# A change to a kernel

A Trainium2 kernel in Tile. Each change is traced through the code before it is run; then its result is given, and at the end why.

## The inputs

From the reference program:

~~~python
D_MODEL = 1024
BATCH = 1
SEQ = 512
DEPTH = 2
EPS = 1e-6
D_FF = 2816
Q_BLOCK = 128
NUM_BUCKETS = 32
MAX_DISTANCE = 1024
ROPE_THETA = 10000.0
NEG_BIG = -1e30
DIFF_HEADS = 4
DIFF_QK_DIM = 32
DIFF_V_DIM = 64
DIL_HEADS = 6
DIL_HEAD_DIM = 64
DIL_PATTERNS = ((128, 1), (512, 4), (2048, 16))
MLA_HEADS = 6
MLA_Q_RANK = 256
MLA_KV_RANK = 128
MLA_NOPE_DIM = 64
MLA_ROPE_DIM = 32
MLA_V_DIM = 64
DIFF_WIDTH = DIFF_HEADS * DIFF_V_DIM
DIL_WIDTH = DIL_HEADS * DIL_HEAD_DIM
MLA_WIDTH = MLA_HEADS * MLA_V_DIM
MIX_WIDTH = DIFF_WIDTH + DIL_WIDTH + MLA_WIDTH
BIAS_HEADS = DIFF_HEADS + DIL_HEADS
IN_SIZES = (DIFF_HEADS * 2 * DIFF_QK_DIM, DIFF_HEADS * 2 * DIFF_QK_DIM, DIFF_WIDTH,
            DIL_WIDTH, DIL_WIDTH, DIL_WIDTH,
            MLA_Q_RANK, MLA_KV_RANK + MLA_ROPE_DIM)
IN_WIDTH = sum(IN_SIZES)
kernel_name = 'hybrid_parallel_diff_dilated_mla_encoder'
_drawn_inputs = setup_inputs
def setup_inputs(seed: int = 0) -> dict:
    key = jax.random.key(seed)
    keys = iter(jax.random.split(key, 32))
    L = DEPTH
    def w(shape, fan_in):
        return jax.random.normal(next(keys), shape, jnp.float32) * fan_in ** -0.5
    def g(shape):
        return 1.0 + 0.05 * jax.random.normal(next(keys), shape, jnp.float32)
    return {
        'x': jax.random.normal(next(keys), (BATCH, SEQ, D_MODEL), jnp.float32),
        'rel_bias': 0.5 * jax.random.normal(next(keys), (NUM_BUCKETS, BIAS_HEADS), jnp.float32),
        'ffn1_norm': g((L, D_MODEL)),
        'ffn1_wg': w((L, D_MODEL, D_FF), D_MODEL),
        'ffn1_wu': w((L, D_MODEL, D_FF), D_MODEL),
        'ffn1_wd': w((L, D_FF, D_MODEL), D_FF),
        'mix_norm': g((L, D_MODEL)),
        'w_in': w((L, D_MODEL, IN_WIDTH), D_MODEL),
        'diff_q_norm': g((L, DIFF_QK_DIM)),
        'diff_k_norm': g((L, DIFF_QK_DIM)),
        'diff_lambda': 0.1 * jax.random.normal(next(keys), (L, 4, DIFF_QK_DIM), jnp.float32),
        'diff_subln': g((L, DIFF_V_DIM)),
        'dil_q_norm': g((L, DIL_HEAD_DIM)),
        'dil_k_norm': g((L, DIL_HEAD_DIM)),
        'mla_q_norm': g((L, MLA_Q_RANK)),
        'mla_q_up': w((L, MLA_Q_RANK, MLA_HEADS * (MLA_NOPE_DIM + MLA_ROPE_DIM)), MLA_Q_RANK),
        'mla_kv_norm': g((L, MLA_KV_RANK)),
        'mla_kv_up': w((L, MLA_KV_RANK, MLA_HEADS * (MLA_NOPE_DIM + MLA_V_DIM)), MLA_KV_RANK),
        'mla_qn': g((L, MLA_NOPE_DIM + MLA_ROPE_DIM)),
        'mla_kn': g((L, MLA_NOPE_DIM + MLA_ROPE_DIM)),
        'w_o': w((L, MIX_WIDTH, D_MODEL), MIX_WIDTH),
        'ffn2_norm': g((L, D_MODEL)),
        'ffn2_wg': w((L, D_MODEL, D_FF), D_MODEL),
        'ffn2_wu': w((L, D_MODEL, D_FF), D_MODEL),
        'ffn2_wd': w((L, D_FF, D_MODEL), D_FF),
    }
def setup_inputs(seed=0):
    import zlib
    import numpy as np
    out = dict(_drawn_inputs(seed))
    spreads = {}
    factors = {'diff_q_norm': 2.886,
     'dil_q_norm': 8.0,
     'dil_k_norm': 8.0,
     'mla_q_norm': 8.0,
     'mla_kv_norm': 7.051,
     'mla_qn': 8.0,
     'mla_kn': 8.0}
    for name, (base, spread) in spreads.items():
        noise = np.random.default_rng([zlib.crc32(name.encode()), seed]).standard_normal(out[name].shape)
        drawn = base * np.exp(spread * noise) if base else spread * noise
        out[name] = __import__('jax').numpy.asarray(drawn.astype(out[name].dtype))
    for name, factor in factors.items():
        out[name] = (out[name] * factor).astype(out[name].dtype)
    return out
~~~

## The kernel

This version passes the check below.

~~~python
import math
from contextlib import ExitStack
import numpy as np
import concourse.bass as bass
import concourse.tile as tile
from concourse import mybir
from concourse.masks import make_identity
from concourse._compat import with_exitstack
F32 = mybir.dt.float32
F32R = mybir.dt.float32r
AF = mybir.ActivationFunctionType
ALU = mybir.AluOpType
AX = mybir.AxisListType
PSUM = bass.MemoryType.PSUM
DRAM = bass.MemoryType.DRAM
P = 128
D = 1024
S = 512
L = 2
FF = 2816
KD = D // P
NT = S // P
EPS = 1e-6
BIG = 3.0e38
DIFF_H, DIL_H, MLA_H = 4, 6, 6
HEADS = DIFF_H + DIL_H
C_DQ, C_DV, C_LQ, C_LV, C_MQ = 0, 512, 768, 1536, 1920
LAG_T, LAG_AV, PREP = 2, 3, 1
FF_GROUPS = (4, 4, 4, 4, 4, 2)
@with_exitstack
def encoder_kernel(ctx: ExitStack, tc, T: dict, out):
    nc = tc.nc
    cp = ctx.enter_context(tc.tile_pool(name="cp", bufs=1))
    sb = ctx.enter_context(tc.tile_pool(name="sb", bufs=1))
    ps = ctx.enter_context(tc.tile_pool(name="ps", bufs=2, space=PSUM))
    dr = ctx.enter_context(tc.tile_pool(name="dr", bufs=1, space=DRAM))
    uid = [0]
    def nm(s):
        uid[0] += 1
        return f"{s}_{uid[0]}"
    def bank(tag):
        return ps.tile([P, 512], F32, tag=tag, bufs=PS_BUFS[tag], name=nm("ps" + tag))
    def t2k(tag, bufs, dt=F32, shape=(P, 512)):
        return sb.tile(list(shape), dt, tag=tag, bufs=bufs, name=nm(tag))
    def small(tag, shape, bufs=3):
        return sb.tile(list(shape), F32, tag=tag, bufs=bufs, name=nm(tag))
    PS_BUFS = {"A": 2, "B": 2, "C": 1, "D": 2, "E": 1}
    N_XG, N_A, N_PT, N_RAW, N_W, N_QK = 16, 6, 2, 2, 4, 8
    def split(hi, lo, src, scale=None):
        if scale is None:
            nc.scalar.activation(hi, src, AF.Copy)
            nc.vector.tensor_tensor(out=lo, in0=src, in1=hi.bitcast(F32), op=ALU.subtract)
        else:
            nc.scalar.activation(hi, src, AF.Copy, scale=scale)
            nc.vector.scalar_tensor_tensor(
                out=lo, in0=src, scalar=scale, in1=hi.bitcast(F32), op0=ALU.mult, op1=ALU.subtract
            )
    def mm3(o, a, b):
        n = len(a)
        for i in range(n):
            (ah, al), (bh, bl) = a[i], b[i]
            nc.tensor.matmul(o, ah, bh, start=(i == 0), stop=False)
            nc.tensor.matmul(o, ah, bl, start=False, stop=False)
            nc.tensor.matmul(o, al, bh, start=False, stop=(i == n - 1))
    ident = cp.tile([P, P], F32, name="ident")
    make_identity(nc, ident)
    ones = cp.tile([P, P], F32, name="ones")
    nc.vector.memset(ones, 1.0)
    nhalf = cp.tile([P, 64], F32, name="nhalf")
    nc.gpsimd.memset(nhalf, -0.5)
    def rstd(dst, ssq, n, cols):
        nc.vector.tensor_scalar(dst, ssq, 1.0 / n, EPS, op0=ALU.mult, op1=ALU.add)
        nc.gpsimd.tensor_tensor(out=dst, in0=dst, in1=nhalf[:, :cols], op=ALU.pow)
    xtok = []
    for t in range(NT):
        xt_ = sb.tile([P, D], F32, tag="whi", bufs=N_W, name=nm("xtok"))
        nc.sync.dma_start(xt_, T["x"][0, t * P:(t + 1) * P, :])
        xtok.append(xt_)
    grow = sb.tile([P, P], F32, tag="zn", bufs=3, name="grow")
    nc.vector.memset(grow, 1.0)
    G_COL = {}
    r0 = 0
    for name in ("ffn1_norm", "mix_norm", "ffn2_norm", "mla_q_norm", "mla_kv_norm"):
        n = T[name].shape[1] // P
        nc.scalar.dma_start(grow[r0:r0 + L * n, :], T[name].rearrange("l (k p) -> (l k) p", p=P))
        G_COL[name] = (r0, n)
        r0 += L * n
    for name, rep, w in (("diff_q_norm", 3, 32), ("diff_k_norm", 3, 32), ("dil_q_norm", 2, 64),
                         ("dil_k_norm", 2, 64), ("mla_qn", 1, 64), ("mla_kn", 1, 64)):
        for j in range(rep):
            nc.scalar.dma_start(grow[r0:r0 + L, j * w:(j + 1) * w], T[name][:, 0:w])
        G_COL[name] = (r0, 1)
        r0 += L
    gT = cp.tile([P, P], F32, name="gT")
    pg = bank("D")
    nc.tensor.transpose(pg[:, :P], grow, ident)
    nc.vector.tensor_copy(gT, pg[:, :P])
    def gcol(name, l, k=0):
        a, n = G_COL[name]
        c = a + l * n + k
        return gT[:, c:c + 1]
    for name, sc in (("diff_q_norm", 32 ** -0.5), ("dil_q_norm", 64 ** -0.5), ("mla_qn", 96 ** -0.5)):
        a, _ = G_COL[name]
        nc.vector.tensor_scalar(gT[:, a:a + L], gT[:, a:a + L], sc, None, op0=ALU.mult)
    xT = [cp.tile([P, S], F32, name=f"xT{k}") for k in range(KD)]
    for k in range(KD):
        px = bank("ABCD"[k % 4])
        for t in range(NT):
            nc.tensor.transpose(px[:, t * P:(t + 1) * P], xtok[t][:, k * P:(k + 1) * P], ident)
        nc.vector.tensor_copy(xT[k], px)
    def norm_operand(name, l):
        xg, sq = [], None
        for k in range(KD):
            h = t2k("xg", N_XG, F32R)
            lo = t2k("xg", N_XG, F32R)
            split(h, lo, xT[k], gcol(name, l, k))
            xg.append((h, lo))
            s_ = t2k("qk", N_QK)
            nc.scalar.activation(s_, xT[k], AF.Square)
            if k == 0:
                sq = t2k("o", 3)
                nc.gpsimd.tensor_copy(sq, s_)
            else:
                nc.gpsimd.tensor_tensor(out=sq, in0=sq, in1=s_, op=ALU.add)
        pst = bank("C")
        for t in range(NT):
            nc.tensor.matmul(pst[:, t:t + 1], sq[:, t * P:(t + 1) * P], ones[:, 0:1], start=True, stop=True)
        r = small("r", [P, NT], 2)
        rstd(r, pst[:, 0:NT], D, NT)
        return xg, r
    def row_bcast(r):
        dg = t2k("qk", N_QK)
        for t in range(NT):
            nc.vector.tensor_scalar(dg[:, t * P:(t + 1) * P], ident, r[:, t:t + 1], None, op0=ALU.mult)
        pb = bank("E")
        nc.tensor.matmul(pb, ones, dg, start=True, stop=True)
        rb = t2k("o", 3)
        nc.vector.tensor_copy(rb, pb)
        return rb
    def wload(src, shape):
        raw = sb.tile(list(shape), F32, tag="raw", bufs=N_RAW, name=nm("raw"))
        nc.sync.dma_start(raw, src)
        return raw
    def wsplit(src, shape):
        h = sb.tile(list(shape), F32R, tag="whi", bufs=N_W, name=nm("whi"))
        lo = sb.tile(list(shape), F32R, tag="wlo", bufs=N_W, name=nm("wlo"))
        split(h, lo, src)
        return h, lo
    def ffn(l, pre, last):
        xg, r = norm_operand(pre + "_norm", l)
        rb = row_bcast(r)
        wg = T[pre + "_wg"][l].rearrange("(k p) c -> p k c", p=P)
        wu = T[pre + "_wu"][l].rearrange("(k p) c -> p k c", p=P)
        wd = T[pre + "_wd"][l].rearrange("(j p) c -> p j c", p=P)
        m0 = 0
        for gi, gn in enumerate(FF_GROUPS):
            aT = []
            for m in range(m0, m0 + gn, 2):
                cols = slice(m * P, (m + 2) * P)
                rg = wload(wg[:, :, cols], [P, KD, 2 * P])
                ru = wload(wu[:, :, cols], [P, KD, 2 * P])
                for i in range(2):
                    c = slice(i * P, (i + 1) * P)
                    gh, gl = wsplit(rg[:, :, c], [P, KD, P])
                    pG = bank("A")
                    mm3(pG, [(gh[:, k, :], gl[:, k, :]) for k in range(KD)], xg)
                    uh, ul = wsplit(ru[:, :, c], [P, KD, P])
                    pU = bank("B")
                    mm3(pU, [(uh[:, k, :], ul[:, k, :]) for k in range(KD)], xg)
                    tg = t2k("qk", N_QK)
                    nc.vector.tensor_tensor(out=tg, in0=pG, in1=rb, op=ALU.mult)
                    sg = t2k("qk", N_QK)
                    nc.scalar.activation(sg, tg, AF.Silu)
                    tu = t2k("qk", N_QK)
                    nc.vector.tensor_tensor(out=tu, in0=pU, in1=rb, op=ALU.mult)
                    nc.vector.tensor_tensor(out=tu, in0=tu, in1=sg, op=ALU.mult)
                    ah = t2k("a", N_A, F32R)
                    al = t2k("a", N_A, F32R) if len(aT) < 2 else t2k("pt", N_PT, F32R)
                    split(ah, al, tu)
                    aT.append((ah, al))
            for dp in range(KD // 2):
                rw = wload(wd[:, m0:m0 + gn, 2 * dp * P:2 * (dp + 1) * P], [P, gn, 2 * P])
                for i in range(2):
                    d = 2 * dp + i
                    dh, dl = wsplit(rw[:, :, i * P:(i + 1) * P], [P, gn, P])
                    pY = bank("D")
                    mm3(pY, [(dh[:, j, :], dl[:, j, :]) for j in range(gn)], aT)
                    nc.vector.scalar_tensor_tensor(
                        out=xT[d], in0=pY, scalar=0.5, in1=xT[d], op0=ALU.mult, op1=ALU.add
                    )
                    if last and gi == len(FF_GROUPS) - 1:
                        store_out(d)
            m0 += gn
    def store_out(d):
        po = bank("C")
        for t in range(NT):
            nc.tensor.transpose(po[:, t * P:(t + 1) * P], xT[d][:, t * P:(t + 1) * P], ident)
        o = t2k("qk", N_QK)
        nc.vector.tensor_copy(o, po)
        nc.scalar.dma_start(
            out[0, :, d * P:(d + 1) * P].rearrange("(t p) c -> p t c", p=P),
            o.rearrange("p (t c) -> p t c", t=NT),
        )
    rb33 = cp.tile([33, HEADS], F32, name="rb33")
    nc.vector.memset(rb33, 0.0)
    nc.vector.memset(rb33[32:33, DIFF_H:HEADS], 1.0)
    nc.scalar.dma_start(rb33[0:32, :], T["rel_bias"])
    oh = sb.tile([33, 1024], F32, tag="raw", bufs=N_RAW, name="oh")
    nc.scalar.dma_start(oh, T["c_onehot"])
    vec = sb.tile([HEADS, 1024], F32, tag="wlo", bufs=N_W, name="vec")
    for j in range(2):
        pv = bank("C")
        nc.tensor.matmul(pv[:HEADS, :], rb33, oh[:, j * 512:(j + 1) * 512], start=True, stop=True)
        nc.vector.tensor_copy(vec[:, j * 512:(j + 1) * 512], pv[:HEADS, :])
    dvec = dr.tile([HEADS, 1024], F32, name="dvec")
    nc.scalar.dma_start(dvec, vec)
    drep = [dr.tile([P, 1024], F32, name=f"drep{h}") for h in range(HEADS)]
    for h in range(HEADS):
        nc.scalar.dma_start(drep[h], dvec[h:h + 1, :].to_broadcast([P, 1024]))
    def toeplitz(h):
        b = sb.tile([P, 896], F32, tag="toe", bufs=2, name=nm("toe"))
        nc.scalar.dma_start(b, bass.AP(drep[h].tensor, drep[h].offset + 127, [[1023, P], [1, 896]]))
        return b
    lamb = sb.tile([P, L, 4, 32], F32, tag="zn", bufs=3, name="lamb")
    nc.scalar.dma_start(lamb, T["diff_lambda"][None, :, :, :].to_broadcast([P, L, 4, 32]))
    lpr = sb.tile([P, L, 2, 32], F32, tag="zn", bufs=3, name="lpr")
    nc.vector.tensor_tensor(out=lpr, in0=lamb[:, :, 0::2, :], in1=lamb[:, :, 1::2, :], op=ALU.mult)
    ldot = cp.tile([P, L, 2], F32, name="ldot")
    nc.vector.tensor_reduce(out=ldot, in_=lpr, axis=AX.X, op=ALU.add)
    lexp = cp.tile([P, L, 2], F32, name="lexp")
    nc.scalar.activation(lexp, ldot, AF.Exp)
    nlam = cp.tile([P, L], F32, name="nlam")
    nc.vector.tensor_tensor(out=nlam, in0=lexp[:, :, 1], in1=lexp[:, :, 0], op=ALU.subtract)
    subg = cp.tile([P, L, 64], F32, name="subg")
    nc.scalar.dma_start(subg, T["diff_subln"][None, :, :].to_broadcast([P, L, 64]))
    for l in range(L):
        li = 0.8 - 0.6 * math.exp(-0.3 * (l + 1))
        nc.vector.tensor_scalar(nlam[:, l:l + 1], nlam[:, l:l + 1], -li, None, op0=ALU.add)
        nc.vector.tensor_scalar(subg[:, l, :], subg[:, l, :], 1.0 - li, None, op0=ALU.mult)
    cs = sb.tile([P, NT, 2, 16], F32, tag="zn", bufs=3, name="cs")
    nc.scalar.dma_start(cs, T["c_rope"].rearrange("(t p) a c -> p t a c", p=P))
    ropeC, ropeS = {}, {}
    for nme in ("mla_qn", "mla_kn"):
        gr = sb.tile([P, L, 32], F32, tag="zn", bufs=3, name=nm("gr"))
        nc.scalar.dma_start(gr, T[nme][None, :, 64:96].to_broadcast([P, L, 32]))
        for l in range(L):
            c_ = cp.tile([P, NT, 2, 16], F32, name=nm("rc"))
            s_ = cp.tile([P, NT, 2, 16], F32, name=nm("rs"))
            for a in range(2):
                g_ = gr[:, l, None, a * 16:(a + 1) * 16].to_broadcast([P, NT, 16])
                nc.vector.tensor_tensor(out=c_[:, :, a, :], in0=cs[:, :, 0, :], in1=g_, op=ALU.mult)
                g_ = gr[:, l, None, (1 - a) * 16:(2 - a) * 16].to_broadcast([P, NT, 16])
                nc.vector.tensor_tensor(out=s_[:, :, a, :], in0=cs[:, :, 1, :], in1=g_, op=ALU.mult)
            nc.vector.tensor_scalar(s_[:, :, 0, :], s_[:, :, 0, :], -1.0, None, op0=ALU.mult)
            ropeC[nme, l], ropeS[nme, l] = c_, s_
    def mixer(l):
        xg, r = norm_operand("mix_norm", l)
        win = T["w_in"][l].rearrange("(k p) c -> p k c", p=P)
        def project(c0, n, dst):
            wl_ = []
            def load():
                raw = wload(win[:, :, c0:c0 + n], [P, KD, n])
                for hh in range(2):
                    h, lo = wsplit(raw[:, hh * 4:(hh + 1) * 4, :], [P, 4, n])
                    wl_.extend((h[:, k, :], lo[:, k, :]) for k in range(4))
            def piece(t):
                if t == 0:
                    load()
                pp = bank("A")
                tk = slice(t * P, (t + 1) * P)
                mm3(pp[:, :n], [(a[:, tk], b[:, tk]) for a, b in xg], wl_)
                nc.scalar.activation(dst(t), pp[:, :n], AF.Copy, scale=r[:, t:t + 1])
            return [lambda t=t: piece(t) for t in range(NT)]
        def group_ssq(z, a0, ng, w, rs):
            def piece(t):
                s_ = sb.tile([P, ng, w], F32, tag="zsq", bufs=1, name=nm("zsq"))
                nc.scalar.activation(s_.rearrange("p g d -> p (g d)"), z[:, t, a0 * w:(a0 + ng) * w], AF.Square)
                nc.vector.tensor_reduce(out=rs[:, t, :], in_=s_, axis=AX.X, op=ALU.add)
            return [lambda t=t: piece(t) for t in range(NT)]
        def flat_rstd(rs, w):
            rf = rs.rearrange("p t g -> p (t g)")
            rstd(rf, rf, w, rf.shape[-1])
        def transpose4(zsel, rows, tag="C"):
            pt = bank(tag)
            for t in range(NT):
                nc.tensor.transpose(pt[:rows, t * P:(t + 1) * P], zsel(t), ident)
            return pt
        mixT = []
        def close_pair(o):
            pt = transpose4(lambda t: o[:, t, :], P)
            h = t2k("xg", N_XG, F32R)
            lo = t2k("xg", N_XG, F32R)
            split(h, lo, pt)
            mixT.append((h, lo))
        def norm_heads(z, g, w, rsg, rep):
            zn = sb.tile([P, NT, rep, w], F32, tag="zn", bufs=3, name=nm("zn"))
            for rp in range(rep):
                nc.gpsimd.tensor_tensor(
                    out=zn[:, :, rp, :], in0=z[:, :, g * w:(g + 1) * w],
                    in1=rsg.to_broadcast([P, NT, w]), op=ALU.mult,
                )
            return zn
        class Head:
            bias = None
            maps = 1
            toe = None
        zd = sb.tile([P, NT, 512], F32, tag="zd", bufs=1, name=nm("zd"))
        rsd = [small("rsd", [P, NT, 8], 2) for _ in range(2)]
        for j in range(2):
            for f in project(256 * j, 256, lambda t: zd[:, t, 256 * j:256 * (j + 1)]):
                f()
            for f in group_ssq(zd, 8 * j, 8, 32, rsd[j]):
                f()
            flat_rstd(rsd[j], 32)
        vd = sb.tile([P, NT, 256], F32, tag="v1", bufs=1, name=nm("vd"))
        for f in project(C_DV, 256, lambda t: vd[:, t, :]):
            f()
        o_cur = {}
        def pair_of(key, h):
            if h % 2 == 0:
                o_cur[key] = sb.tile([P, NT, P], F32, tag="o", bufs=3, name=nm("o"))
            return o_cur[key]
        def diff_head(h):
            hd = Head()
            hd.maps = 2
            hd.bias = h
            qk = {}
            def prep(c, j):
                g = 2 * h + c
                gname = ("diff_q_norm", "diff_k_norm")[j]
                zn = norm_heads(zd, j * 8 + g, 32, rsd[j][:, :, g:g + 1], 3)
                pt = transpose4(lambda t: zn[:, t].rearrange("p a b -> p (a b)"), 96)
                qt = t2k("qk", N_QK, F32R)
                gc = gcol(gname, l)
                nc.scalar.activation(qt[:96], pt[:96], AF.Copy, scale=gc[:96])
                b0 = 64 if j == 0 else 32
                sl = slice(b0, b0 + 32)
                nc.vector.scalar_tensor_tensor(
                    out=qt[sl], in0=pt[sl], scalar=gc[sl], in1=qt[sl].bitcast(F32),
                    op0=ALU.mult, op1=ALU.subtract,
                )
                qk[c, j] = qt
            hd.prep = [lambda c=c, j=j: prep(c, j) for c in range(2) for j in range(2)]
            def score(c, t, pS):
                nc.tensor.matmul(pS, qk[c, 0][:96, t * P:(t + 1) * P], qk[c, 1][:96, :], start=True, stop=True)
            hd.score = score
            hd.v = lambda kt: vd[:, kt, h * 64:(h + 1) * 64]
            def done(av, inv):
                o = pair_of("d", h)
                w = small("dw", [P, NT, 64], 1)
                nc.vector.tensor_tensor(out=w, in0=av, in1=inv, op=ALU.mult)
                w2 = small("dw2", [P, NT, 64], 1)
                nc.scalar.activation(w2, w, AF.Square)
                rr = small("drr", [P, NT], 2)
                nc.vector.tensor_reduce(out=rr, in_=w2, axis=AX.X, op=ALU.add)
                rstd(rr, rr, 64, NT)
                nc.vector.tensor_tensor(out=w, in0=w, in1=rr[:, :, None].to_broadcast([P, NT, 64]), op=ALU.mult)
                nc.vector.tensor_tensor(
                    out=o[:, :, (h % 2) * 64:(h % 2) * 64 + 64], in0=w,
                    in1=subg[:, l, None, :].to_broadcast([P, NT, 64]), op=ALU.mult,
                )
                if h % 2 == 1:
                    late.append(lambda: close_pair(o))
            hd.done = done
            return hd
        zl = sb.tile([P, NT, 768], F32, tag="zl", bufs=1, name=nm("zl"))
        vl = sb.tile([P, NT, 384], F32, tag="v2", bufs=1, name=nm("vl"))
        rsl = [small("rsl", [P, NT, 6], 2) for _ in range(2)]
        fill = []
        for j in range(3):
            fill += project(C_LQ + 256 * j, 256, lambda t, j=j: zl[:, t, 256 * j:256 * (j + 1)])
            if j:
                fill += group_ssq(zl, 6 * (j - 1), 6, 64, rsl[j - 1])
                fill.append(lambda j=j: flat_rstd(rsl[j - 1], 64))
        for j in range(2):
            fill += project(C_LV + 192 * j, 192, lambda t, j=j: vl[:, t, 192 * j:192 * (j + 1)])
        def scaled_out(key, h):
            def done(av, inv):
                o = pair_of(key, h)
                nc.vector.tensor_tensor(out=o[:, :, (h % 2) * 64:(h % 2) * 64 + 64], in0=av, in1=inv, op=ALU.mult)
                if h % 2 == 1:
                    late.append(lambda: close_pair(o))
            return done
        def dil_head(h):
            hd = Head()
            hd.bias = DIFF_H + h
            qk = {}
            def prep(j):
                zn = norm_heads(zl, j * 6 + h, 64, rsl[j][:, :, h:h + 1], 2)
                pt = transpose4(lambda t: zn[:, t].rearrange("p a b -> p (a b)"), P, "CA"[j])
                gc = gcol(("dil_q_norm", "dil_k_norm")[j], l)
                hi = t2k("qk", N_QK, F32R)
                if j == 0:
                    nc.scalar.activation(hi, pt, AF.Copy, scale=gc)
                    nc.vector.scalar_tensor_tensor(
                        out=hi[64:], in0=pt[64:], scalar=gc[64:], in1=hi[64:].bitcast(F32),
                        op0=ALU.mult, op1=ALU.subtract,
                    )
                    qk[0] = hi
                else:
                    lo = t2k("qk", N_QK, F32R)
                    split(hi, lo, pt, gc)
                    qk[1], qk[2] = hi, lo
            hd.prep = [lambda j=j: prep(j) for j in range(2)]
            def score(c, t, pS):
                q = qk[0][:, t * P:(t + 1) * P]
                nc.tensor.matmul(pS, q, qk[1], start=True, stop=False)
                nc.tensor.matmul(pS, q, qk[2], start=False, stop=True)
            hd.score = score
            hd.v = lambda kt: vl[:, kt, h * 64:(h + 1) * 64]
            hd.done = scaled_out("l", h)
            return hd
        zm = sb.tile([P, NT, 416], F32, tag="zm", bufs=1, name=nm("zm"))
        for j in range(2):
            fill += project(C_MQ + 208 * j, 208, lambda t, j=j: zm[:, t, 208 * j:208 * (j + 1)])
        st = small("mst", [P, 3, NT], 1)
        rqc = small("rqc", [P, 2, NT], 1)
        lat = []
        def lat_stats():
            for t in range(NT):
                for i, (a, b) in enumerate(((0, 256), (256, 384), (384, 416))):
                    s_ = sb.tile([P, 256], F32, tag="zsq", bufs=1, name=nm("zsq"))
                    nc.scalar.activation(s_[:, :b - a], zm[:, t, a:b], AF.Square, accum_out=st[:, i, t:t + 1])
            for i, n in enumerate((256, 128)):
                nc.vector.tensor_scalar(rqc[:, i, :], st[:, i, :], 1.0 / n, EPS, op0=ALU.mult, op1=ALU.add)
            rqcf = rqc.rearrange("p a t -> p (a t)")
            nc.gpsimd.tensor_tensor(out=rqcf, in0=rqcf, in1=nhalf[:, :2 * NT], op=ALU.pow)
        def lat_operand(j):
            pt = transpose4(lambda t: zm[:, t, j * P:(j + 1) * P], P)
            hi = t2k("xg", N_XG, F32R)
            lo = t2k("xg", N_XG, F32R)
            split(hi, lo, pt, gcol("mla_q_norm", l, j) if j < 2 else gcol("mla_kv_norm", l))
            lat.append((hi, lo))
        fill.append(lat_stats)
        fill += [lambda j=j: lat_operand(j) for j in range(3)]
        zq = sb.tile([P, NT, MLA_H, 96], F32, tag="zq", bufs=1, name=nm("zq"))
        vm = sb.tile([P, NT, 384], F32, tag="v1", bufs=1, name=nm("vm"))
        zk = sb.tile([P, NT, MLA_H, 64], F32, tag="zd", bufs=1, name=nm("zk"))
        rq = [small("rsq", [P, NT, 3], 2) for _ in range(2)]
        rk = small("rsk", [P, NT, MLA_H], 1)
        def q_up():
            raw = wload(T["mla_q_up"][l].rearrange("(k p) c -> p k c", p=P), [P, 2, 576])
            for j in range(2):
                h_, l_ = wsplit(raw[:, :, 288 * j:288 * (j + 1)], [P, 2, 288])
                for t in range(NT):
                    tk = slice(t * P, (t + 1) * P)
                    pp = bank("A")
                    mm3(pp[:, :288], [(lat[k][0][:, tk], lat[k][1][:, tk]) for k in range(2)],
                        [(h_[:, k, :], l_[:, k, :]) for k in range(2)])
                    nc.scalar.activation(
                        zq[:, t, 3 * j:3 * j + 3, :].rearrange("p a b -> p (a b)"), pp[:, :288], AF.Copy,
                        scale=rqc[:, 0, t:t + 1],
                    )
        def kv_up():
            raw = wload(T["mla_kv_up"][l], [P, 768])
            for j in range(2):
                h_, l_ = wsplit(raw[:, 384 * j:384 * (j + 1)], [P, 384])
                for t in range(NT):
                    tk = slice(t * P, (t + 1) * P)
                    pp = bank("A")
                    mm3(pp[:, :384], [(lat[2][0][:, tk], lat[2][1][:, tk])], [(h_, l_)])
                    p3 = pp[:, :384].rearrange("p (h c) -> p h c", h=3)
                    nc.scalar.activation(
                        zk[:, t, 3 * j:3 * j + 3, :], p3[:, :, 0:64], AF.Copy, scale=rqc[:, 1, t:t + 1]
                    )
                    nc.vector.tensor_scalar(
                        vm[:, t, 192 * j:192 * (j + 1)].rearrange("p (h c) -> p h c", h=3), p3[:, :, 64:128],
                        rqc[:, 1, t:t + 1], None, op0=ALU.mult,
                    )
        def k_ssq():
            for t in range(NT):
                s_ = sb.tile([P, MLA_H, 64], F32, tag="zsq", bufs=1, name=nm("zsq"))
                nc.scalar.activation(s_, zk[:, t], AF.Square)
                nc.vector.tensor_reduce(out=rk[:, t, :], in_=s_, axis=AX.X, op=ALU.add)
            nc.vector.tensor_tensor(
                out=rk, in0=rk, in1=st[:, 2, :][:, :, None].to_broadcast([P, NT, MLA_H]), op=ALU.add
            )
            flat_rstd(rk, 96)
        kr = small("kr", [P, NT, 32], 1)
        kr2 = small("kr2", [P, NT, 32], 1)
        def rotary():
            c_, s_ = ropeC["mla_kn", l], ropeS["mla_kn", l]
            for a in range(2):
                nc.vector.tensor_tensor(
                    out=kr2[:, :, 16 * a:16 * a + 16], in0=zm[:, :, 400 - 16 * a:416 - 16 * a], in1=s_[:, :, a, :],
                    op=ALU.mult,
                )
            nc.vector.tensor_tensor(
                out=kr, in0=zm[:, :, 384:416], in1=c_.rearrange("p t a c -> p t (a c)"), op=ALU.mult
            )
            nc.vector.tensor_tensor(out=kr, in0=kr, in1=kr2, op=ALU.add)
            c_, s_ = ropeC["mla_qn", l], ropeS["mla_qn", l]
            rot = sb.tile([P, NT, MLA_H, 32], F32, tag="toe", bufs=2, name=nm("rot"))
            for a in range(2):
                nc.vector.tensor_tensor(
                    out=rot[:, :, :, 16 * a:16 * a + 16], in0=zq[:, :, :, 80 - 16 * a:96 - 16 * a],
                    in1=s_[:, :, None, a, :].to_broadcast([P, NT, MLA_H, 16]), op=ALU.mult,
                )
            for a in range(2):
                qs = zq[:, :, :, 64 + 16 * a:80 + 16 * a]
                nc.vector.tensor_tensor(
                    out=qs, in0=qs, in1=c_[:, :, None, a, :].to_broadcast([P, NT, MLA_H, 16]), op=ALU.mult
                )
            nc.vector.tensor_tensor(out=zq[:, :, :, 64:96], in0=zq[:, :, :, 64:96], in1=rot, op=ALU.add)
        fill += [q_up, kv_up]
        for j in range(2):
            fill += group_ssq(zq.rearrange("p t h c -> p t (h c)"), 3 * j, 3, 96, rq[j])
            fill.append(lambda j=j: flat_rstd(rq[j], 96))
        fill += [k_ssq, rotary]
        def mla_head(h):
            hd = Head()
            qk = {}
            def prep(j):
                zn = sb.tile([P, NT, 96], F32, tag="zn", bufs=3, name=nm("zn"))
                if j == 0:
                    nc.gpsimd.tensor_tensor(
                        out=zn, in0=zq[:, :, h, :], in1=rq[h // 3][:, :, h % 3:h % 3 + 1].to_broadcast([P, NT, 96]),
                        op=ALU.mult,
                    )
                else:
                    nc.gpsimd.tensor_tensor(
                        out=zn[:, :, 0:64], in0=zk[:, :, h, :],
                        in1=rk[:, :, h:h + 1].to_broadcast([P, NT, 64]), op=ALU.mult,
                    )
                    nc.gpsimd.tensor_tensor(
                        out=zn[:, :, 64:96], in0=kr, in1=rk[:, :, h:h + 1].to_broadcast([P, NT, 32]), op=ALU.mult
                    )
                pt = transpose4(lambda t: zn[:, t, :], 96, "CA"[j])
                hi = t2k("qk", N_QK, F32R)
                lo = t2k("qk", N_QK, F32R)
                split(hi[:96], lo[:96], pt[:96], gcol(("mla_qn", "mla_kn")[j], l)[:96])
                qk[j] = (hi, lo)
            hd.prep = [lambda j=j: prep(j) for j in range(2)]
            def score(c, t, pS):
                tk = slice(t * P, (t + 1) * P)
                mm3(pS, [(qk[0][0][:96, tk], qk[0][1][:96, tk])], [(qk[1][0][:96, :], qk[1][1][:96, :])])
            hd.score = score
            hd.v = lambda kt: vm[:, kt, h * 64:(h + 1) * 64]
            hd.done = scaled_out("m", h)
            return hd
        late = []
        heads = [diff_head(h) for h in range(DIFF_H)] + [dil_head(h) for h in range(DIL_H)]
        heads += [mla_head(h) for h in range(MLA_H)]
        units = [(hd, t) for hd in heads for t in range(NT)]
        exps, pts = {}, {}
        def stage_score(u):
            hd, t = u
            if t == 0:
                hd.sums = [small(f"sum{c}", [P, NT], 4) for c in range(hd.maps)]
                if hd.bias is not None:
                    hd.toe = toeplitz(hd.bias)
            es = []
            for c in range(hd.maps):
                pS = bank("B")
                hd.score(c, t, pS)
                mx = small("mx", [P, 1], 8)
                e = t2k("a", N_A)
                acc = hd.sums[c][:, t:t + 1]
                if hd.toe is not None:
                    nc.vector.tensor_tensor_reduce(
                        out=e, in0=pS, in1=hd.toe[:, 384 - P * t:896 - P * t], op0=ALU.add, op1=ALU.min,
                        scale=-1.0, scalar=BIG, accum_out=mx,
                    )
                    nc.scalar.activation(e, e, AF.Exp, bias=mx, scale=-1.0, accum_out=acc)
                else:
                    nc.vector.tensor_reduce(out=mx, in_=pS, axis=AX.X, op=ALU.max, negate=True)
                    nc.scalar.activation(e, pS, AF.Exp, bias=mx, accum_out=acc)
                es.append(e)
            if hd.maps == 2:
                rec = small("rec", [P, 1], 8)
                nc.vector.reciprocal(rec, hd.sums[1][:, t:t + 1])
                nc.vector.tensor_tensor(out=rec, in0=rec, in1=hd.sums[0][:, t:t + 1], op=ALU.mult)
                nc.vector.tensor_tensor(out=rec, in0=rec, in1=nlam[:, l:l + 1], op=ALU.mult)
                nc.vector.scalar_tensor_tensor(
                    out=es[0], in0=es[1], scalar=rec, in1=es[0], op0=ALU.mult, op1=ALU.add
                )
            exps[id(hd), t] = es[0]
        def stage_transpose(u):
            hd, t = u
            e = exps.pop((id(hd), t))
            pT = bank("D")
            for kt in range(NT):
                nc.tensor.transpose(pT[:, kt * P:(kt + 1) * P], e[:, kt * P:(kt + 1) * P], ident)
            pt = t2k("pt", N_PT)
            nc.scalar.activation(pt, pT, AF.Copy)
            pts[id(hd), t] = pt
        def stage_av(u):
            hd, t = u
            if t == 0:
                hd.av = bank("E")
            pt = pts.pop((id(hd), t))
            for kt in range(NT):
                nc.tensor.matmul(
                    hd.av[:, t * 64:(t + 1) * 64], pt[:, kt * P:(kt + 1) * P], hd.v(kt),
                    start=(kt == 0), stop=(kt == NT - 1),
                )
            if t == NT - 1:
                inv = small("inv", [P, NT])
                nc.vector.reciprocal(inv, hd.sums[0])
                hd.done(hd.av[:, :256].rearrange("p (t d) -> p t d", t=NT), inv[:, :, None].to_broadcast([P, NT, 64]))
        for f in heads[0].prep:
            f()
        n_diff = DIFF_H * NT
        total_fill = len(fill)
        for i in range(len(units) + LAG_AV):
            if i < len(units):
                hd, t = units[i]
                hi_ = heads.index(hd)
                stage_score(units[i])
                if hi_ + 1 < len(heads):
                    nx = heads[hi_ + 1].prep
                    for k in range(min(t * PREP, len(nx)), min((t + 1) * PREP, len(nx))):
                        nx[k]()
            if 0 <= i - LAG_T < len(units):
                stage_transpose(units[i - LAG_T])
            if 0 <= i - LAG_AV < len(units):
                stage_av(units[i - LAG_AV])
            if i < n_diff - NT:
                k0, k1 = (total_fill * j // (n_diff - NT) for j in (i, i + 1))
                for f in fill[k0:k1]:
                    f()
            elif late:
                late.pop(0)()
        while late:
            late.pop(0)()
        wo = T["w_o"][l].rearrange("(k p) c -> p k c", p=P)
        for dp in range(KD // 2):
            rw = wload(wo[:, :, 2 * dp * P:2 * (dp + 1) * P], [P, KD, 2 * P])
            for i in range(2):
                d = 2 * dp + i
                wh, wl_ = wsplit(rw[:, :, i * P:(i + 1) * P], [P, KD, P])
                pY = bank("A")
                mm3(pY, [(wh[:, k, :], wl_[:, k, :]) for k in range(KD)], mixT)
                nc.vector.tensor_tensor(out=xT[d], in0=pY, in1=xT[d], op=ALU.add)
    ctx.enter_context(tc.manual_schedule(engines={mybir.EngineType.SP}))
    for l in range(L):
        ffn(l, "ffn1", False)
        mixer(l)
        ffn(l, "ffn2", l == L - 1)
def _shape_constants():
    rel = np.arange(1024) - 511
    n = np.abs(rel)
    nf = np.maximum(n, 1).astype(np.float32)
    large = 8 + (np.log(nf / np.float32(8)) / np.float32(math.log(128.0)) * np.float32(8)).astype(np.int32)
    large = np.minimum(large, 15)
    bucket = np.where(rel > 0, 16, 0) + np.where(n < 8, n, large)
    onehot = np.zeros((33, 1024), np.float32)
    onehot[bucket, np.arange(1024)] = 1.0
    mult = (n <= 64).astype(int) + ((n <= 256) & (rel % 4 == 0)) + (rel % 16 == 0)
    onehot[32] = np.where(mult > 0, np.log(np.maximum(mult, 1)), -1e30).astype(np.float32)
    half = np.arange(16, dtype=np.float32) / np.float32(16)
    inv = np.float32(10000.0) ** (-half)
    ang = np.arange(S, dtype=np.float32)[:, None] * inv[None, :]
    rope = np.stack([np.cos(ang), np.sin(ang)], axis=1).astype(np.float32)
    return {"c_onehot": onehot, "c_rope": rope}
_INS = ['x', 'rel_bias', 'ffn1_norm', 'ffn1_wg', 'ffn1_wu', 'ffn1_wd', 'mix_norm', 'w_in',
        'diff_q_norm', 'diff_k_norm', 'diff_lambda', 'diff_subln', 'dil_q_norm', 'dil_k_norm',
        'mla_q_norm', 'mla_q_up', 'mla_kv_norm', 'mla_kv_up', 'mla_qn', 'mla_kn', 'w_o',
        'ffn2_norm', 'ffn2_wg', 'ffn2_wu', 'ffn2_wd']
_OUTS = [((1, S, D), 'float32')]
def kernel(**inputs):
    import concourse.bacc as _bacc
    from concourse.bass_utils import run_bass_kernel_spmd as _run
    nc = _bacc.Bacc("TRN2", target_bir_lowering=False, num_devices=1)
    arrays, args = {}, {}
    given = [(n, np.ascontiguousarray(inputs[n])) for n in _INS] + list(_shape_constants().items())
    for name, a in given:
        arrays[f"in_{name}_dram"] = a
        args[name] = nc.dram_tensor(
            f"in_{name}_dram", a.shape, mybir.dt.from_np(a.dtype), kind="ExternalInput"
        ).ap()
    outs = [
        nc.dram_tensor(f"out_{i}_dram", shape, mybir.dt.from_np(np.dtype(dt)), kind="ExternalOutput").ap()
        for i, (shape, dt) in enumerate(_OUTS)
    ]
    with tile.TileContext(nc) as tc:
        encoder_kernel(tc, args, outs[0])
    r = _run(nc, [arrays], core_ids=[0])
    got = tuple(r.results[0][f"out_{i}_dram"] for i in range(len(_OUTS)))
    return got[0]
~~~

## The check

Each version is built for the chip and then run in the instruction-level simulator with its race detector on. The run must end, and the outputs must be finite and agree with the reference within bounds. A version can fail by a data race, a semaphore race, a deadlock, NaN or inf, wrong values, a read of memory that it has not written, or a refusal by the build. The simulator fills memory that was never written with NaN and refuses most reads of bytes that still belong to an earlier tile. Tile gives a tile its slot at its first write; tiles of one tag take their slots in the order in which the code first writes them, while other ready work may be reordered; a deadlock over slots is found when the kernel is built.

## Change 1, to the kernel above

~~~diff
--- before.py
+++ after.py
@@ -26,7 +26,7 @@
 HEADS = DIFF_H + DIL_H
 C_DQ, C_DV, C_LQ, C_LV, C_MQ = 0, 512, 768, 1536, 1920
 LAG_T, LAG_AV, PREP = 2, 3, 1
-FF_GROUPS = (4, 4, 4, 4, 4, 2)
+FF_GROUPS = (2, 4, 4, 4, 4, 4)
 @with_exitstack
 def encoder_kernel(ctx: ExitStack, tc, T: dict, out):
     nc = tc.nc
@@ -152,32 +152,28 @@
         wg = T[pre + "_wg"][l].rearrange("(k p) c -> p k c", p=P)
         wu = T[pre + "_wu"][l].rearrange("(k p) c -> p k c", p=P)
         wd = T[pre + "_wd"][l].rearrange("(j p) c -> p j c", p=P)
-        m0 = 0
-        for gi, gn in enumerate(FF_GROUPS):
-            aT = []
-            for m in range(m0, m0 + gn, 2):
-                cols = slice(m * P, (m + 2) * P)
-                rg = wload(wg[:, :, cols], [P, KD, 2 * P])
-                ru = wload(wu[:, :, cols], [P, KD, 2 * P])
-                for i in range(2):
-                    c = slice(i * P, (i + 1) * P)
-                    gh, gl = wsplit(rg[:, :, c], [P, KD, P])
-                    pG = bank("A")
-                    mm3(pG, [(gh[:, k, :], gl[:, k, :]) for k in range(KD)], xg)
-                    uh, ul = wsplit(ru[:, :, c], [P, KD, P])
-                    pU = bank("B")
-                    mm3(pU, [(uh[:, k, :], ul[:, k, :]) for k in range(KD)], xg)
-                    tg = t2k("qk", N_QK)
-                    nc.vector.tensor_tensor(out=tg, in0=pG, in1=rb, op=ALU.mult)
-                    sg = t2k("qk", N_QK)
-                    nc.scalar.activation(sg, tg, AF.Silu)
-                    tu = t2k("qk", N_QK)
-                    nc.vector.tensor_tensor(out=tu, in0=pU, in1=rb, op=ALU.mult)
-                    nc.vector.tensor_tensor(out=tu, in0=tu, in1=sg, op=ALU.mult)
-                    ah = t2k("a", N_A, F32R)
-                    al = t2k("a", N_A, F32R) if len(aT) < 2 else t2k("pt", N_PT, F32R)
-                    split(ah, al, tu)
-                    aT.append((ah, al))
+        def gate_up(m, raws, aT):
+            i = m % 2
+            c = slice(i * P, (i + 1) * P)
+            rg, ru = raws
+            gh, gl = wsplit(rg[:, :, c], [P, KD, P])
+            pG = bank("A")
+            mm3(pG, [(gh[:, k, :], gl[:, k, :]) for k in range(KD)], xg)
+            uh, ul = wsplit(ru[:, :, c], [P, KD, P])
+            pU = bank("B")
+            mm3(pU, [(uh[:, k, :], ul[:, k, :]) for k in range(KD)], xg)
+            tg = t2k("qk", N_QK)
+            nc.vector.tensor_tensor(out=tg, in0=pG, in1=rb, op=ALU.mult)
+            sg = t2k("qk", N_QK)
+            nc.scalar.activation(sg, tg, AF.Silu)
+            tu = t2k("qk", N_QK)
+            nc.vector.tensor_tensor(out=tu, in0=pU, in1=rb, op=ALU.mult)
+            nc.vector.tensor_tensor(out=tu, in0=tu, in1=sg, op=ALU.mult)
+            ah = t2k("a", N_A, F32R)
+            al = t2k("a", N_A, F32R) if len(aT) < 2 else t2k("pt", N_PT, F32R)
+            split(ah, al, tu)
+            aT.append((ah, al))
+        def down(m0, gn, aT, final):
             for dp in range(KD // 2):
                 rw = wload(wd[:, m0:m0 + gn, 2 * dp * P:2 * (dp + 1) * P], [P, gn, 2 * P])
                 for i in range(2):
@@ -188,11 +184,24 @@
                     nc.vector.scalar_tensor_tensor(
                         out=xT[d], in0=pY, scalar=0.5, in1=xT[d], op0=ALU.mult, op1=ALU.add
                     )
-                    if last and gi == len(FF_GROUPS) - 1:
+                    if final and last:
                         store_out(d)
+        m0, pending = 0, None
+        for gn in FF_GROUPS:
+            aT = []
+            for m in range(m0, m0 + gn):
+                if m % 2 == 0:
+                    cols = slice(m * P, (m + 2) * P)
+                    raws = (wload(wg[:, :, cols], [P, KD, 2 * P]), wload(wu[:, :, cols], [P, KD, 2 * P]))
+                gate_up(m, raws, aT)
+                if m % 2 == 1 and pending is not None:
+                    down(*pending, False)
+                    pending = None
+            pending = (m0, gn, aT)
             m0 += gn
+        down(*pending, True)
     def store_out(d):
-        po = bank("C")
+        po = bank("ABCE"[d % 4])
         for t in range(NT):
             nc.tensor.transpose(po[:, t * P:(t + 1) * P], xT[d][:, t * P:(t + 1) * P], ident)
         o = t2k("qk", N_QK)
@@ -201,58 +210,59 @@
             out[0, :, d * P:(d + 1) * P].rearrange("(t p) c -> p t c", p=P),
             o.rearrange("p (t c) -> p t c", t=NT),
         )
-    rb33 = cp.tile([33, HEADS], F32, name="rb33")
-    nc.vector.memset(rb33, 0.0)
-    nc.vector.memset(rb33[32:33, DIFF_H:HEADS], 1.0)
-    nc.scalar.dma_start(rb33[0:32, :], T["rel_bias"])
-    oh = sb.tile([33, 1024], F32, tag="raw", bufs=N_RAW, name="oh")
-    nc.scalar.dma_start(oh, T["c_onehot"])
-    vec = sb.tile([HEADS, 1024], F32, tag="wlo", bufs=N_W, name="vec")
-    for j in range(2):
-        pv = bank("C")
-        nc.tensor.matmul(pv[:HEADS, :], rb33, oh[:, j * 512:(j + 1) * 512], start=True, stop=True)
-        nc.vector.tensor_copy(vec[:, j * 512:(j + 1) * 512], pv[:HEADS, :])
-    dvec = dr.tile([HEADS, 1024], F32, name="dvec")
-    nc.scalar.dma_start(dvec, vec)
-    drep = [dr.tile([P, 1024], F32, name=f"drep{h}") for h in range(HEADS)]
-    for h in range(HEADS):
-        nc.scalar.dma_start(drep[h], dvec[h:h + 1, :].to_broadcast([P, 1024]))
+    drep, ropeC, ropeS = [], {}, {}
+    nlam = cp.tile([P, L], F32, name="nlam")
+    subg = cp.tile([P, L, 64], F32, name="subg")
+    def setup():
+        rb33 = cp.tile([33, HEADS], F32, name="rb33")
+        nc.vector.memset(rb33, 0.0)
+        nc.vector.memset(rb33[32:33, DIFF_H:HEADS], 1.0)
+        nc.scalar.dma_start(rb33[0:32, :], T["rel_bias"])
+        oh = sb.tile([33, 1024], F32, tag="zl", bufs=1, name="oh")
+        nc.scalar.dma_start(oh, T["c_onehot"])
+        vec = sb.tile([HEADS, 1024], F32, tag="zq", bufs=1, name="vec")
+        for j in range(2):
+            pv = bank("C")
+            nc.tensor.matmul(pv[:HEADS, :], rb33, oh[:, j * 512:(j + 1) * 512], start=True, stop=True)
+            nc.vector.tensor_copy(vec[:, j * 512:(j + 1) * 512], pv[:HEADS, :])
+        dvec = dr.tile([HEADS, 1024], F32, name="dvec")
+        nc.scalar.dma_start(dvec, vec)
+        drep.extend(dr.tile([P, 1024], F32, name=f"drep{h}") for h in range(HEADS))
+        for h in range(HEADS):
+            nc.scalar.dma_start(drep[h], dvec[h:h + 1, :].to_broadcast([P, 1024]))
+        lamb = sb.tile([P, L, 4, 32], F32, tag="zn", bufs=3, name="lamb")
+        nc.scalar.dma_start(lamb, T["diff_lambda"][None, :, :, :].to_broadcast([P, L, 4, 32]))
+        lpr = sb.tile([P, L, 2, 32], F32, tag="zn", bufs=3, name="lpr")
+        nc.vector.tensor_tensor(out=lpr, in0=lamb[:, :, 0::2, :], in1=lamb[:, :, 1::2, :], op=ALU.mult)
+        ldot = cp.tile([P, L, 2], F32, name="ldot")
+        nc.vector.tensor_reduce(out=ldot, in_=lpr, axis=AX.X, op=ALU.add)
+        lexp = cp.tile([P, L, 2], F32, name="lexp")
+        nc.scalar.activation(lexp, ldot, AF.Exp)
+        nc.vector.tensor_tensor(out=nlam, in0=lexp[:, :, 1], in1=lexp[:, :, 0], op=ALU.subtract)
+        nc.scalar.dma_start(subg, T["diff_subln"][None, :, :].to_broadcast([P, L, 64]))
+        for l in range(L):
+            li = 0.8 - 0.6 * math.exp(-0.3 * (l + 1))
+            nc.vector.tensor_scalar(nlam[:, l:l + 1], nlam[:, l:l + 1], -li, None, op0=ALU.add)
+            nc.vector.tensor_scalar(subg[:, l, :], subg[:, l, :], 1.0 - li, None, op0=ALU.mult)
+        cs = sb.tile([P, NT, 2, 16], F32, tag="zn", bufs=3, name="cs")
+        nc.scalar.dma_start(cs, T["c_rope"].rearrange("(t p) a c -> p t a c", p=P))
+        for nme in ("mla_qn", "mla_kn"):
+            gr = sb.tile([P, L, 32], F32, tag="zn", bufs=3, name=nm("gr"))
+            nc.scalar.dma_start(gr, T[nme][None, :, 64:96].to_broadcast([P, L, 32]))
+            for l in range(L):
+                c_ = cp.tile([P, NT, 2, 16], F32, name=nm("rc"))
+                s_ = cp.tile([P, NT, 2, 16], F32, name=nm("rs"))
+                for a in range(2):
+                    g_ = gr[:, l, None, a * 16:(a + 1) * 16].to_broadcast([P, NT, 16])
+                    nc.vector.tensor_tensor(out=c_[:, :, a, :], in0=cs[:, :, 0, :], in1=g_, op=ALU.mult)
+                    g_ = gr[:, l, None, (1 - a) * 16:(2 - a) * 16].to_broadcast([P, NT, 16])
+                    nc.vector.tensor_tensor(out=s_[:, :, a, :], in0=cs[:, :, 1, :], in1=g_, op=ALU.mult)
+                nc.vector.tensor_scalar(s_[:, :, 0, :], s_[:, :, 0, :], -1.0, None, op0=ALU.mult)
+                ropeC[nme, l], ropeS[nme, l] = c_, s_
     def toeplitz(h):
         b = sb.tile([P, 896], F32, tag="toe", bufs=2, name=nm("toe"))
         nc.scalar.dma_start(b, bass.AP(drep[h].tensor, drep[h].offset + 127, [[1023, P], [1, 896]]))
         return b
-    lamb = sb.tile([P, L, 4, 32], F32, tag="zn", bufs=3, name="lamb")
-    nc.scalar.dma_start(lamb, T["diff_lambda"][None, :, :, :].to_broadcast([P, L, 4, 32]))
-    lpr = sb.tile([P, L, 2, 32], F32, tag="zn", bufs=3, name="lpr")
-    nc.vector.tensor_tensor(out=lpr, in0=lamb[:, :, 0::2, :], in1=lamb[:, :, 1::2, :], op=ALU.mult)
-    ldot = cp.tile([P, L, 2], F32, name="ldot")
-    nc.vector.tensor_reduce(out=ldot, in_=lpr, axis=AX.X, op=ALU.add)
-    lexp = cp.tile([P, L, 2], F32, name="lexp")
-    nc.scalar.activation(lexp, ldot, AF.Exp)
-    nlam = cp.tile([P, L], F32, name="nlam")
-    nc.vector.tensor_tensor(out=nlam, in0=lexp[:, :, 1], in1=lexp[:, :, 0], op=ALU.subtract)
-    subg = cp.tile([P, L, 64], F32, name="subg")
-    nc.scalar.dma_start(subg, T["diff_subln"][None, :, :].to_broadcast([P, L, 64]))
-    for l in range(L):
-        li = 0.8 - 0.6 * math.exp(-0.3 * (l + 1))
-        nc.vector.tensor_scalar(nlam[:, l:l + 1], nlam[:, l:l + 1], -li, None, op0=ALU.add)
-        nc.vector.tensor_scalar(subg[:, l, :], subg[:, l, :], 1.0 - li, None, op0=ALU.mult)
-    cs = sb.tile([P, NT, 2, 16], F32, tag="zn", bufs=3, name="cs")
-    nc.scalar.dma_start(cs, T["c_rope"].rearrange("(t p) a c -> p t a c", p=P))
-    ropeC, ropeS = {}, {}
-    for nme in ("mla_qn", "mla_kn"):
-        gr = sb.tile([P, L, 32], F32, tag="zn", bufs=3, name=nm("gr"))
-        nc.scalar.dma_start(gr, T[nme][None, :, 64:96].to_broadcast([P, L, 32]))
-        for l in range(L):
-            c_ = cp.tile([P, NT, 2, 16], F32, name=nm("rc"))
-            s_ = cp.tile([P, NT, 2, 16], F32, name=nm("rs"))
-            for a in range(2):
-                g_ = gr[:, l, None, a * 16:(a + 1) * 16].to_broadcast([P, NT, 16])
-                nc.vector.tensor_tensor(out=c_[:, :, a, :], in0=cs[:, :, 0, :], in1=g_, op=ALU.mult)
-                g_ = gr[:, l, None, (1 - a) * 16:(2 - a) * 16].to_broadcast([P, NT, 16])
-                nc.vector.tensor_tensor(out=s_[:, :, a, :], in0=cs[:, :, 1, :], in1=g_, op=ALU.mult)
-            nc.vector.tensor_scalar(s_[:, :, 0, :], s_[:, :, 0, :], -1.0, None, op0=ALU.mult)
-            ropeC[nme, l], ropeS[nme, l] = c_, s_
     def mixer(l):
         xg, r = norm_operand("mix_norm", l)
         win = T["w_in"][l].rearrange("(k p) c -> p k c", p=P)
@@ -635,6 +645,8 @@
     ctx.enter_context(tc.manual_schedule(engines={mybir.EngineType.SP}))
     for l in range(L):
         ffn(l, "ffn1", False)
+        if l == 0:
+            setup()
         mixer(l)
         ffn(l, "ffn2", l == L - 1)
 def _shape_constants():
~~~

### Trace

1. The diff in order.
   - `FF_GROUPS` becomes (2, 4, 4, 4, 4, 4).
   - The `ffn` body is split into `gate_up` and `down`. `down` of a group is delayed until two `gate_up` calls of the next group are issued. Tags: `a`, `pt`, `qk`, `raw`, `whi`, `wlo`; banks A, B, D.
   - `store_out` takes its bank from `"ABCE"[d % 4]`.
   - The bias, lambda and rope tables move into `setup()`. `oh` goes from `raw` to `zl`, and `vec` from `wlo` to `zq`.
   - `nlam`, `subg`, `drep`, `ropeC` and `ropeS` are created outside `setup()`.
   - `setup()` is called after the first `ffn`, inside the SP manual schedule.

2. Group coverage. 2 + 5·4 = 22 and 2816 / 128 = 22. Group starts are 0, 2, 6, 10, 14, 18, all even. For m = 0, 2, ... `raws` is loaded, and the odd m reuses it with `i = m % 2`. At m = 21 the columns end at 22·128 = 2816. Every block is read once and in bounds.

3. Calls of `down`. Groups 0 to 4 run `down(*pending, False)` at m = 3, 7, 11, 15, 19; `pending` is then None at m = 5, 9, 13, 17, 21. Group 5 leaves (18, 4, aT), consumed by `down(*pending, True)`. Each group is added to `xT` exactly once. The list `aT` is rebound per group while the tuple keeps the old list, so the operands are the right ones. `m0` is a parameter inside `down`, so the outer counter cannot leak in.

4. Does an early `down` damage an input of a later `gate_up`? `gate_up` reads `xg` and `rb`, both taken from `xT` before the loop. `xT` is not read again by gate or up. The six additions are the same sum partitioned differently, which changes only rounding.

5. Slots of `a` (6) and `pt` (2). Group 0 writes 4 `a` tiles. m = 2 takes the fifth and sixth. m = 3 needs two more while group 0 is unread, and `down(0)` stands after it in the text. Is this a cycle? The write blocked is `split(ah, al, tu)` of m = 3.
   `down(0)` needs `raw` slots, freed when `wsplit` of m = 3 has read `rg` and `ru`. It also needs `whi` and `wlo` slots, freed by matmuls of m = 2 and 3, then bank D and `xT`. None of those waits on `ah` or `al` of m = 3. Tags are ordered each by itself, and `down(0)` first-writes no `a`, `pt` or `qk` tile. The work of `down(0)` is therefore ready and can be placed before the blocked split.

6. Middle trip. Group 1 holds m = 2, 3 as four `a`, and m = 4, 5 as two `a` plus two `pt`: exactly 6 and 2. Group 2, m = 6, finds no `a` slot, and m = 7 neither, until `down(1)` finishes.
   - `qk`: tg, sg, tu for m = 6 and 7 make six of 8, with both `tu` held. The last product of m = 7 needs no slot of `a`.
   - Banks: `pG` and `pU` of m = 6 and 7 use A 2 and B 2, released by the multiplies with `rb`.
   - `raw`: SP order is rg(6), ru(6), then rw 0 to 3 of `down(1)`, then rg(8). The first two are freed by the splits of m = 6 and 7; each rw by its two splits.
   - `whi` and `wlo`: four each; two tiles for m = 6, two for m = 7, then the `down` pairs, all freed by PE work whose outputs have banks.
   After all eight d of `down(1)` have read `aT`, six `a` slots return; m = 6 and 7 take four, m = 8 and 9 take two, and `pt` is free again. No edge returns from `down(1)` to the blocked splits.

7. This closure depends on ACT and DVE work passing a split held by a slot. Only SP is in `manual_schedule`; ACT, DVE and PE remain under the scheduler, where other ready work may be reordered. In strict text order step 5 would be a deadlock, so this is the riskiest place, but SP never carries a blocked `a` write.

8. Last trip. `down(18, 4, aT, True)` has no newer `gate_up` behind it. The next `ffn` or the mixer starts with `norm_operand`, which needs the finished `xT`. Its later `a` writers come after those releases.

9. `store_out`. d = 0..7 gives A, B, C, E twice. All four tags exist in `PS_BUFS`, whose sum is 2+2+1+2+1 = 8 banks. pY stays in D. Each po is [128, 512] fp32, one bank, written by PE transposes and read by VectorE, both legal for PSUM in the Trainium skill (PSUM). The tile read releases it; no open accumulation shares the bank. `o` from `qk` is copied before the DMA reads it.

10. `setup()` buffers. `oh` is [33, 1024] fp32, 4096 bytes, in `zl`, whose mixer tile has 4·768·4 = 12288. `vec` is 4096 bytes in `zq`, whose mixer tile has 4·576·4 = 9216. Neither tag grows, and `raw` (8192) and `wlo` (4096) keep their maxima. Could the mixer's `zl` reuse `oh` too soon? Its first write follows in tag order and waits for both `pv` matmuls that read `oh`. `zq` likewise waits for the DMA into `dvec`. Neither reader needs mixer output.

11. `zn` order stays grow, lamb, lpr, cs, gr, gr over three slots: cs takes grow's, the first gr takes lamb's after `lpr`, the second takes lpr's after `ldot`. `cs` lives to the end, and no fourth live tile is needed. The pv tiles use bank C between finished users.

12. Names and first reads. `drep` is filled by `extend` before the mixer calls `toeplitz`, ten entries for heads 0 to 9. `nlam` is written by the subtract, then shifted by column; `subg` by the DMA, then scaled. `ropeC` and `ropeS` get all four keys. Inside `setup` the objects are mutated, never rebound, so the closures in `mixer` see them. Layer 1 reads the same `cp` tiles, never rewritten. `rb33` is fully zeroed first, then row 32 and rows 0 to 31 are filled under Tile's overlap tracking.

13. DMA engines in `setup` are all `nc.scalar`, so the SP order is untouched. The Toeplitz read starts at 127 with step 1023: partition 127 reads 127 + 127·1023 = 130048 through 130943, within 131072 elements. Its writer is the broadcast DMA into the same DRAM tensor handle, traced earlier.

14. Weighing: no missing writer, illegal operand or space growth appears. The riskiest new access is `split(ah, al, tu)` for m = 6, whose slot comes from `down(1)` issued later. It is closed by `rw = wload(...)` and the tags in `down`, none of which waits on that split, with ACT, DVE and PE free to be reordered. The forecast is a pass, with deadlock at build as the remaining risk.

Verdict before the run: it passes the check (chance of passing: 77 in 100).

### Result

The version passed the check.

## Why change 1 passed

A near version deadlocked:

~~~text
DeadlockException: Deadlock detected!
Tile raw_81_458 (needed by I-459, InstDMACopy from kernel.py::142) is waiting for a slot of tag 'raw' of pool 'sb' (bufs=2); all of that tag's slots are held by raw_68_385, raw_69_387.
Tile toe_758_4373 (needed by I-4374, InstDMACopy from kernel.py::264) is waiting for a slot of tag 'toe' of pool 'sb' (bufs=2); all of that tag's slots are held by toe_583_3256, toe_663_3754.
If the tiles on a line above must be live at the same time, raise bufs= for their tag or give some of them another tag.
  line 688, in kernel: with tile.TileContext(nc) as tc:
~~~

From that version to this one:

~~~diff
--- before.py
+++ after.py
@@ -195,5 +195,5 @@
                     raws = (wload(wg[:, :, cols], [P, KD, 2 * P]), wload(wu[:, :, cols], [P, KD, 2 * P]))
                 gate_up(m, raws, aT)
-                if pending is not None:
+                if m % 2 == 1 and pending is not None:
                     down(*pending, False)
                     pending = None
~~~

The tightest place is the pair of `raw` slots (`N_RAW` is 2). For an even m the code loads `rg` and `ru`, and each is read by `wsplit` twice: its first half at even m, its second at odd m. The line `if m % 2 == 1 and pending is not None:` puts `down` after both readings, so the first `rw = wload(...)` waits only for splits written before it.

In the near version `down` ran after the even m. Its `rw` then needed a `raw` slot while `rg` and `ru` still awaited the odd `gate_up`. Those later splits need `whi` and `wlo` tiles that come after `down`'s own in tag order, and `down`'s are written from `rw`. That closes a cycle. The message shows it: `raw_81_458`, a DMA, waits while `raw_68_385` and `raw_69_387` hold both slots. Counting the `nm` calls from the start gives 68 and 69 for `rg` and `ru` of m = 2, and 81 for the first `rw` of `down(0)`. The `toe` line is likely a consequence: later loads stop because the heads that release them never run.

The deciding rule is the stated tag order of first writes plus the two `raw` slots, seen in the code; the message names the tag. The kernel before the change called `down` after all `gate_up` work of the group. Tile found the deadlock while building, so nothing reached a chip.

The trace in hindsight. The forecast was right. Steps 5 and 6 decided it: step 5 says the `raw` slots are "freed when `wsplit` of m = 3 has read `rg` and `ru`", and step 6 gives the SP order rg(6), ru(6), then the four `rw`. The pass settles the doubt of step 7: the `a` split held for a slot did not stop `down` from being placed, so the build found no deadlock. Step 14 ranked that split as riskiest; the near run shows the placement of `down` against the second half of `rg` and `ru` is a break that really occurs one condition away.

To carry over. When a block that loads into a tag is moved between two uses of tiles of that tag, count the slots still held at that point, and check whether the reads that free them need tiles ordered after the moved block's own.
